# A change to a kernel

A Trainium2 kernel in Tile. Each change is traced through the code before it is run; then its result is given, and at the end why.

## The inputs

From the reference program:

~~~python
D_MODEL = 1024
BATCH = 1
SEQ = 512
DEPTH = 2
HEAD_DIM = 64
N_HEADS = 4
BRANCH_WIDTH = N_HEADS * HEAD_DIM
N_BRANCHES = 4
Q_BLOCK = 128
RMS_EPS = 1e-6
DSW_PATTERNS = ((128, 1), (512, 4), (2048, 16))
MLA_Q_RANK = 192
MLA_KV_RANK = 128
MLA_NOPE_DIM = 64
MLA_ROPE_DIM = 32
MLA_V_DIM = 64
ROPE_THETA = 10000.0
NSA_CMP_BLOCK = 32
NSA_CMP_STRIDE = 16
NSA_CMP_HIDDEN = 128
NSA_SEL_BLOCK = 64
NSA_TOP_N = 16
NSA_WINDOW = 512
NSA_KV_DIM = 64
NSA_FORCE_SCORE = 1e9
N_ALIBI_HEADS = 8
D_IN = sum(w for _, w in IN_SPLITS)
kernel_name = "hybrid_gated_dilated_mla_nsa_stickbreaking"
_drawn_inputs = setup_inputs
def setup_inputs(seed: int = 0) -> dict:
    key = jax.random.key(seed)
    ks = jax.random.split(key, 18)
    f32 = jnp.float32
    def nrm(k, shape, fan_in):
        return jax.random.normal(k, shape, f32) * (fan_in ** -0.5)
    def gain(k, shape):
        return 1.0 + 0.05 * jax.random.normal(k, shape, f32)
    return {
        "x": jax.random.normal(ks[0], (BATCH, SEQ, D_MODEL), f32),
        "norm_g": gain(ks[1], (DEPTH, D_MODEL)),
        "w_in": nrm(ks[2], (DEPTH, D_MODEL, D_IN), D_MODEL),
        "mla_q_norm": gain(ks[3], (DEPTH, MLA_Q_RANK)),
        "mla_w_uq": nrm(ks[4], (DEPTH, MLA_Q_RANK, N_HEADS * (MLA_NOPE_DIM + MLA_ROPE_DIM)), MLA_Q_RANK),
        "mla_kv_norm": gain(ks[5], (DEPTH, MLA_KV_RANK)),
        "mla_w_ukv": nrm(ks[6], (DEPTH, MLA_KV_RANK, N_HEADS * (MLA_NOPE_DIM + MLA_V_DIM)), MLA_KV_RANK),
        "nsa_pos": 0.1 * jax.random.normal(ks[7], (DEPTH, 2, NSA_CMP_BLOCK, NSA_KV_DIM), f32),
        "nsa_w1": nrm(ks[8], (DEPTH, 2, NSA_CMP_BLOCK * NSA_KV_DIM, NSA_CMP_HIDDEN), NSA_CMP_BLOCK * NSA_KV_DIM),
        "nsa_b1": 0.02 * jax.random.normal(ks[9], (DEPTH, 2, NSA_CMP_HIDDEN), f32),
        "nsa_w2": nrm(ks[10], (DEPTH, 2, NSA_CMP_HIDDEN, NSA_KV_DIM), NSA_CMP_HIDDEN),
        "nsa_b2": 0.02 * jax.random.normal(ks[11], (DEPTH, 2, NSA_KV_DIM), f32),
        "w_branch": nrm(ks[12], (DEPTH, N_BRANCHES, BRANCH_WIDTH, D_MODEL), BRANCH_WIDTH),
        "w_merge": nrm(ks[13], (DEPTH, N_BRANCHES, D_MODEL, D_MODEL), D_MODEL),
        "b_merge": 0.02 * jax.random.normal(ks[14], (DEPTH, N_BRANCHES, D_MODEL), f32),
        "w_out": nrm(ks[15], (DEPTH, D_MODEL, D_MODEL), D_MODEL),
        "final_norm_g": gain(ks[16], (D_MODEL,)),
    }
def setup_inputs(seed=0):
    import zlib
    import numpy as np
    out = dict(_drawn_inputs(seed))
    spreads = {}
    factors = {'mla_q_norm': 8.0,
     'mla_kv_norm': 8.0,
     'nsa_pos': 4.018,
     'nsa_b1': 8.0,
     'nsa_b2': 8.0,
     'b_merge': 8.0}
    for name, (base, spread) in spreads.items():
        noise = np.random.default_rng([zlib.crc32(name.encode()), seed]).standard_normal(out[name].shape)
        drawn = base * np.exp(spread * noise) if base else spread * noise
        out[name] = __import__('jax').numpy.asarray(drawn.astype(out[name].dtype))
    for name, factor in factors.items():
        out[name] = (out[name] * factor).astype(out[name].dtype)
    return out
~~~

## The kernel

This version passes the check below. Parts that the changes do not touch are left out, as marked.

~~~python
import math
from contextlib import ExitStack
import numpy as np
import concourse.bass as bass
import concourse.tile as tile
from concourse import mybir
from concourse._compat import with_exitstack
F32 = mybir.dt.float32
F32R = mybir.dt.float32r
AF = mybir.ActivationFunctionType
OP = mybir.AluOpType
PSUM = bass.MemoryType.PSUM
P = 128
DEPTH, S, D, DIN = 2, 512, 1024, 3564
NT = S // P
KD = D // P
NH, HD = 4, 64
QR, KVR, ROPE = 192, 128, 32
HB = HD + ROPE
# ... lines 20 to 22 left out
SLOPES = [2.0 ** -(i + 1) for i in range(8)]
SLOPES_A, SLOPES_C = SLOPES[0::2], SLOPES[1::2]
COL = {}
# ... lines 26 to 30 left out
    COL[_n] = _o
# ... lines 32 to 35 left out
def shape_constants():
# ... lines 37 to 43 left out
    tab = np.zeros((P, 7, S), f)
    for h in range(NH):
        tab[:, h] = np.where(ok, SLOPES_A[h] * d - logc, BIG)
    tab[:, 4] = np.where(d >= 0, 0.0, BIG)
    tab[:, 5] = np.where(d >= 0, d, BIG)
    tab[:, 6] = np.where(d >= 1, 0.0, -BIG)
    t = np.arange(S).reshape(NT, P).T
# ... lines 51 to 57 left out
    small = np.zeros((P, 128 + 32 + 2), f)
    small[:, :128] = np.eye(P)
    r = np.arange(64)
    small[:64, 128:160] = (r[:, None] % 32 == n[None, :])
    for ch in range(2):
        for h in range(2):
            small[64 * h:64 * h + 64, 160 + ch] = -0.125 / SLOPES_C[2 * ch + h]
    return {"tab": tab, "cmp_tab": cmp_tab, "rope_tab": rope_tab, "small": small}
@with_exitstack
def hybrid_trunk(ctx: ExitStack, tc: tile.TileContext, x, norm_g, w_in, mla_q_norm, mla_w_uq, mla_kv_norm,
                 mla_w_ukv, nsa_pos, nsa_w1, nsa_b1, nsa_w2, nsa_b2, w_branch, w_merge, b_merge, w_out,
                 final_norm_g, tab_d, cmp_tab_d, rope_tab_d, small_d, out):
    nc = tc.nc
    V, A, G, T = nc.vector, nc.scalar, nc.gpsimd, nc.tensor
    const = ctx.enter_context(tc.tile_pool(name="const", bufs=1))
    wp = ctx.enter_context(tc.tile_pool(name="wp", bufs=1))
    sb = ctx.enter_context(tc.tile_pool(name="sb", bufs=1))
    ps = ctx.enter_context(tc.tile_pool(name="ps", bufs=1, space=PSUM))
    dram = ctx.enter_context(tc.tile_pool(name="dram", bufs=1, space=bass.MemoryType.DRAM))
    n_names = [0]
    def mk(pool, shape, dt, tag, bufs):
# ... lines 79 to 85 stand in the diff
        return mk(sb, [P, S], F32, "su", 4)
# ... lines 87 to 93 stand in the diff
        return mk(sb, shape, F32, tag, bufs)
    def ps_d():
        return mk(ps, [P, 512], F32, "pd", 3)
    def ps_s():
        return mk(ps, [P, 512], F32, "pss", 2)
    def ps_t():
        return mk(ps, [P, 512], F32, "pt", 2)
    def ps_o():
        return mk(ps, [P, 512], F32, "po", 1)
    small = const.tile([P, 162], F32, name="small")
    nc.sync.dma_start(small, small_d)
# ... lines 105 to 116 stand in the diff
    x_mid = dram.tile([S, D], F32, name="x_mid")
    hT = [const.tile([P, KD, S], F32R, name=f"hT{i}") for i in range(2)]
    def split(hi, lo, src, scale=None, engine=A):
        if scale is None:
            if engine is A:
                A.activation(hi, src, AF.Copy)
            else:
                engine.tensor_copy(hi, src)
            V.tensor_tensor(lo, src, hi.bitcast(F32), op=OP.subtract)
        else:
            A.activation(hi, src, AF.Copy, scale=scale)
            V.scalar_tensor_tensor(lo, src, scale, hi.bitcast(F32), op0=OP.mult, op1=OP.subtract)
    def mm3(acc, sh, sl, mh, ml, start, stop):
        T.matmul(acc, sh, mh, start=start, stop=False)
        T.matmul(acc, sh, ml, start=False, stop=False)
        T.matmul(acc, sl, mh, start=False, stop=stop)
    def bcast_rows(ap, n):
        return bass.AP(tensor=ap.tensor, offset=ap.offset, ap=[[0, P], [1, n]])
    def row_rstd(sq, n, width=1):
        v = tiny([P, width])
        G.tensor_scalar(v, sq, 1.0 / n, EPS, op0=OP.mult, op1=OP.add)
        r = tiny([P, width])
        G.tensor_tensor(r, v, half_neg.to_broadcast([P, width]), op=OP.pow)
        return r
    half_neg = const.tile([P, 1], F32, name="half_neg")
    G.memset(half_neg, -0.5)
    def norm_tile(xt, g_b):
        sq = tiny([P, 3])
        xn = s4([P, D])
        for i in range(2):
            A.activation(xn[:, 512 * i:512 * i + 512], xt[i], AF.Square, accum_out=sq[:, i:i + 1])
        G.tensor_tensor(sq[:, 2:3], sq[:, 0:1], sq[:, 1:2], op=OP.add)
        r = row_rstd(sq[:, 2:3], D)
        for i in range(2):
            V.scalar_tensor_tensor(xn[:, 512 * i:512 * i + 512], xt[i], r, g_b[:, 512 * i:512 * i + 512],
                                   op0=OP.mult, op1=OP.mult)
        return xn
    def to_hT(xn, t):
        for b in range(2):
            pt = ps_t().rearrange("p (a q) -> p a q", a=4)
            for j in range(4):
                c = 4 * b + j
                T.transpose(pt[:, j, :], xn[:, c * P:(c + 1) * P], ident)
            split(hT[0][:, 4 * b:4 * b + 4, t * P:(t + 1) * P], hT[1][:, 4 * b:4 * b + 4, t * P:(t + 1) * P], pt)
    def wview(w, r0, rows, c0, cols):
        return w[r0:r0 + rows, c0:c0 + cols].rearrange("(k p) c -> p k c", p=P)
    class Group:
        def __init__(self, parts, nk):
            self.nk = nk
            self.st = stage([P, nk, 256])
            for k0, k1, c0, c1, ap in parts:
                nc.sync.dma_start(self.st[:, k0:k1, c0:c1], ap)
        def chunk(self, j):
            hi, lo = w5([P, self.nk, P], F32R), w5([P, self.nk, P], F32R)
            split(hi, lo, self.st[:, :, j * P:(j + 1) * P])
            return hi, lo
    def in_group(l, c0):
        return Group([(0, KD, 0, 256, wview(w_in[l], 0, D, c0, 256))], KD)
    def proj_T(w, acc):
        hi, lo = w
        for k in range(KD):
            mm3(acc, hi[:, k], lo[:, k], hT[0][:, k], hT[1][:, k], k == 0, k == KD - 1)
    def natural_weights(parts, width, alloc=None):
        out_ = []
        for q in range(2):
            st = stage([P, 4, width])
            for c0, c1, w, wc in parts:
                nc.sync.dma_start(st[:, :, c0:c1], wview(w, q * 512, 512, wc, c1 - c0))
            for r in range(2):
                hi, lo = ((alloc or s4)([P, 2, width], F32R) for _ in range(2))
                split(hi, lo, st[:, 2 * r:2 * r + 2])
                out_.append((hi, lo))
        return out_
    def proj_nat(ws, src, t, acc):
        for k in range(KD):
            hi, lo = ws[k // 2]
            tok = slice(t * P, (t + 1) * P)
            mm3(acc, src[0](k)[:, tok], src[1](k)[:, tok], hi[:, k % 2], lo[:, k % 2], k == 0, k == KD - 1)
    h_src = (lambda k: hT[0][:, k], lambda k: hT[1][:, k])
    def qk_unit(q, k, base, rows, qt, width):
        s = ps_s()
        r = slice(base, base + rows)
        tok = slice(qt * P, (qt + 1) * P)
        mm3(s[:, :width], q[0][r, tok], q[1][r, tok], k[0][r, :width], k[1][r, :width], True, True)
        return s
    def softmax_unit(s, table, scale, width, gate=None):
        e = unit_tile()
        st = tiny([P, 3], "stat", 12)
        V.tensor_tensor_reduce(e[:, :width], s[:, :width], table, op0=OP.add, op1=OP.min, scale=scale,
                               scalar=3e38, accum_out=st[:, 0:1])
        A.activation(e[:, :width], e[:, :width], AF.Exp, scale=-1.0, bias=st[:, 0:1], accum_out=st[:, 1:2])
        V.reciprocal(st[:, 2:3], st[:, 1:2])
        if gate is None:
            G.tensor_scalar(e[:, :width], e[:, :width], st[:, 2:3], 1.0, op0=OP.mult, op1=OP.mult)
        else:
            G.tensor_scalar(e[:, :width], e[:, :width], st[:, 2:3], gate, op0=OP.mult, op1=OP.mult)
        return e
    def pv_unit(e, qt, v, acc, half, started, last):
        pt = ps_t().rearrange("p (a q) -> p a q", a=4)
        for kb in range(qt + 1):
            T.transpose(pt[:, kb], e[:, kb * P:(kb + 1) * P], ident)
        pT = pt_tile()
        A.activation(pT[:, :qt + 1], pt[:, :qt + 1], AF.Copy)
        o = acc[64 * half:64 * half + 64, qt * P:(qt + 1) * P]
# ... lines 221 to 233 stand in the diff
        A.activation(y[0][:, c], t, AF.Copy)
        G.tensor_tensor(y[1][:, c], t, y[0][:, c].bitcast(F32), op=OP.subtract)
    def rope_nat(dst1, dst2, x1, x2, shape, cos, sin):
        a, b = tiny(shape, "rope", 4), tiny(shape, "rope", 4)
        G.tensor_tensor(a, x1, cos, op=OP.mult)
        G.tensor_tensor(b, x2, sin, op=OP.mult)
        c, d = tiny(shape, "rope", 4), tiny(shape, "rope", 4)
        G.tensor_tensor(c, x1, sin, op=OP.mult)
# ... lines 242 to 247 stand in the diff
        return g_b
    g_b = None
    for t in range(NT):
        xt = s4([P, D])
        A.dma_start(xt, x_rows[t * P:(t + 1) * P])
        if g_b is None:
            g_b = load_gain(norm_g[0])
        xn = norm_tile((xt[:, :512], xt[:, 512:]), g_b)
        to_hT(xn, t)
    for l in range(DEPTH):
# ... lines 258 to 265 stand in the diff
        cv = sb.tile([P, NT, 140], F32, tag="cv", name=f"cv{l}", bufs=1)
        kpe = sb.tile([P, NT, ROPE], F32, tag="kpe", name=f"kpe{l}", bufs=1)
        for t in range(NT):
            acc = ps_d()
            proj_nat(nb_w, h_src, t, acc[:, :NB_W])
            n_ = s2([P, KPE0])
            A.activation(n_, acc[:, :KPE0], AF.Copy)
# ... lines 273 to 311 stand in the diff
            A.activation(j_[:, :QR], nb[t][:, :QR], AF.Square, scale=(KVR / QR) ** 0.5, accum_out=sq[:, 0:1])
            A.activation(j_[:, QR:], nb[t][:, QR:], AF.Square, accum_out=sq[:, 1:2])
            r = row_rstd(sq, KVR, 2)
            V.scalar_tensor_tensor(nb[t][:, :QR], nb[t][:, :QR], r[:, 0:1], gain[:, :QR], op0=OP.mult, op1=OP.mult)
            V.scalar_tensor_tensor(nb[t][:, QR:], nb[t][:, QR:], r[:, 1:2], gain[:, QR:], op0=OP.mult, op1=OP.mult)
        cq = [s4([HB, 2, S], F32R) for _ in range(2)]
        ckv = s4([P, 2, S], F32R)
        for th in range(2):
            pt = ps_t().rearrange("p (k a q) -> p k a q", k=2, a=2)
            for a in range(2):
                for k in range(2):
                    T.transpose(pt[:HB, k, a], nb[2 * th + a][:, k * HB:(k + 1) * HB], ident)
            tk = slice(2 * th * P, (2 * th + 2) * P)
            split(cq[0][:, :, tk], cq[1][:, :, tk], pt[:HB].rearrange("p k a q -> p k (a q)"))
        pt = ps_t()
# ... lines 327 to 332 stand in the diff
        split(uq[0], uq[1], st[:HB, :, :NH * HB])
        st = stage([P, 512])
        nc.sync.dma_start(st, mla_w_ukv[l])
        ukv = s4([P, 2, 512], F32R)
        split(ukv[:, 0], ukv[:, 1], st)
        cos = rope_tab[:, 0, :, None, :].to_broadcast([P, NT, 2, ROPE // 2])
        sin = rope_tab[:, 1, :, None, :].to_broadcast([P, NT, 2, ROPE // 2])
        kpe_r = sb.tile([P, NT, ROPE], F32, tag="kpe_r", name=f"kpe_r{l}", bufs=1)
        rope_nat(kpe_r[:, :, :16], kpe_r[:, :, 16:], kpe[:, :, :16], kpe[:, :, 16:], [P, NT, 16],
                 rope_tab[:, 0], rope_tab[:, 1])
        qn = [s4([P, NT, 2, HB]) for _ in range(2)]
        kn = [s4([P, NT, 2, HB]) for _ in range(2)]
        v_b = s4([P, NT, 256])
        for t in range(NT):
            tok = slice(t * P, (t + 1) * P)
            acc = ps_d()
            for k in range(2):
                mm3(acc[:, :NH * HB], cq[0][:, k, tok], cq[1][:, k, tok], uq[0][:, k], uq[1][:, k], k == 0, k == 1)
            a4 = acc[:, :NH * HB].rearrange("p (h c) -> p h c", h=NH)
            for pr in range(2):
                A.activation(qn[pr][:, t], a4[:, 2 * pr:2 * pr + 2], AF.Copy)
            acc = ps_d()
            mm3(acc, ckv[:, 0, tok], ckv[:, 1, tok], ukv[:, 0], ukv[:, 1], True, True)
            a4 = acc.rearrange("p (h c) -> p h c", h=NH)
            for pr in range(2):
                V.tensor_copy(kn[pr][:, t, :, :HD], a4[:, 2 * pr:2 * pr + 2, :HD])
            V.tensor_copy(v_b[:, t].rearrange("p (h c) -> p h c", h=NH), a4[:, :, HD:])
        for pr in range(2):
# ... lines 361 to 458 stand in the diff
        acc = ps_d()
        proj_T(grp.chunk(0), acc)
        bt = []
        for s_ in range(2):
            sm = s2([P, 16, 32])
            tokv = acc[64 * s_:64 * s_ + 64].rearrange("p (n q r) -> p r q n", r=2, q=8)
# ... lines 465 to 471 stand in the diff
            V.memset(b_[:, :, 31:64:32].bitcast(F32), 0.0)
            split(b_[:, :, :NCMP], b_[:, :, 32:32 + NCMP], sm[:, :, :NCMP])
            bt.append(b_)
        acc = ps_d()
        proj_T(grp.chunk(1), acc)
        ks, kw = s4([P, 2, S], F32R), s4([P, 2, S], F32R)
        for j, o in ((0, ks), (1, kw)):
            src = acc[64 * j:64 * j + 64]
            for hf in range(2):
                r = slice(64 * hf, 64 * hf + 64)
                split(o[r, 0], o[r, 1], src)
        hid = tiny([P, 2, 32], "hid", 1)
        for s_ in range(2):
            st = stage([P, 16, P])
            nc.sync.dma_start(st, nsa_w1[l, s_].rearrange("(q p) c -> p q c", p=P))
            acc = ps_d()
            for q4 in range(4):
                w_ = s4([P, 4, 2, P], F32R)
                split(w_[:, :, 0], w_[:, :, 1], st[:, 4 * q4:4 * q4 + 4])
                for q in range(4):
                    T.matmul(acc[:64, :256], bt[s_][:, 4 * q4 + q], w_[:, q].rearrange("p a c -> p (a c)"),
                             start=(4 * q4 + q == 0), stop=(4 * q4 + q == 15))
            gs = s2([P, 256])
            A.activation(gs[:64], acc[:64, :256], AF.Copy)
            pt = ps_t()
            T.matmul(pt[:, :32], gs[:64, :P], sel, start=True, stop=False)
            T.matmul(pt[:, :32], gs[:32, P:], ident[:32, :32], start=False, stop=True)
            V.tensor_scalar(hid[:, s_], pt[:, :32], b1[:, s_:s_ + 1], None, op0=OP.add)
        c0 = math.sqrt(2.0 / math.pi)
        u = tiny([P, 64], "gelu", 2)
        hf_ = hid.rearrange("p s n -> p (s n)")
        V.tensor_tensor(u, hf_, hf_, op=OP.mult)
        V.tensor_scalar(u, u, 0.044715, 1.0, op0=OP.mult, op1=OP.add)
        V.tensor_tensor(u, u, hf_, op=OP.mult)
        A.activation(u, u, AF.Tanh, scale=c0)
        V.tensor_scalar(u, u, 0.5, 0.5, op0=OP.mult, op1=OP.add)
        V.tensor_tensor(hf_, u, hf_, op=OP.mult)
        pt = ps_t()
        T.matmul(pt[:, :32], w2k.rearrange("p a d -> p (a d)"), hid[:, 0], start=True, stop=True)
        kc = tiny([P, 2, 32], "kc", 1)
        kcr = sb.tile([P, 2, 32], F32R, tag="kcr", name=f"kcr{l}", bufs=1)
        V.tensor_scalar(kc[:, 0], pt[:, :32], b2k, None, op0=OP.add)
        split(kcr[:, 0], kcr[:, 1], kc[:, 0], engine=V)
        hv4 = tiny([P, NH, 32], "hv4", 1)
        V.tensor_copy(hv4, hid[:, 1][:, None, :].to_broadcast([P, NH, 32]))
        pt = ps_t()
        T.matmul(pt[:, :64], hv4.rearrange("p h n -> p (h n)"), w2v, start=True, stop=True)
        vbd = tiny([P, 2, P], "vbd", 1)
        V.memset(vbd, 0.0)
        for h in range(NH):
            V.tensor_tensor(vbd[32 * h:32 * h + 32, h // 2, 64 * (h % 2):64 * (h % 2) + 64],
                            pt[32 * h:32 * h + 32, :64], b2v[32 * h:32 * h + 32], op=OP.add)
        cg = tiny([P, NT, 12], "cg", 1)
# ... lines 525 to 532 stand in the diff
            for t in range(NT):
                tok = slice(t * P, (t + 1) * P)
                q = c_q[h // 2]
                mm3(sc_[h % 2][:, h // 2, t], q[0][r, tok], q[1][r, tok], kcr[r, 0], kcr[r, 1], True, True)
        ec = unit_tile()
        ecv = ec.rearrange("p (h t n) -> p h t n", h=NH, n=32)
        for h in range(NH):
            V.tensor_tensor(ecv[:, h], sc_[h % 2][:, h // 2], cmp_tab, op=OP.add)
        m16 = tiny([P, NH * NT], "m16", 3)
        e16 = ec.rearrange("p (u n) -> p u n", n=32)
        V.tensor_reduce(m16, e16, axis=mybir.AxisListType.X, op=OP.min)
        V.tensor_scalar(m16, m16, 1e29, None, op0=OP.min)
        V.tensor_tensor(e16, e16, m16[:, :, None].to_broadcast([P, NH * NT, 32]), op=OP.subtract)
        for h in range(NH):
            A.activation(ecv[:, h], ecv[:, h], AF.Exp, scale=-SLOPES_C[h])
        s16 = tiny([P, NH * NT], "m16", 3)
        V.tensor_reduce(s16, e16, axis=mybir.AxisListType.X, op=OP.add)
        V.tensor_scalar(s16, s16, 1e-30, None, op0=OP.max)
        r16 = tiny([P, NH * NT], "m16", 3)
        V.reciprocal(r16, s16)
        V.tensor_tensor(r16.rearrange("p (h t) -> p t h", h=NH), r16.rearrange("p (h t) -> p t h", h=NH),
                        cgv[:, :, :, 0], op=OP.mult)
        pc = s2([P, NT, NH, 32])
        for h in range(NH):
            V.tensor_tensor(pc[:, :, h], ecv[:, h],
                            r16[:, h * NT:(h + 1) * NT, None].to_broadcast([P, NT, 32]), op=OP.mult)
        pt = ps_t()
        for t in range(NT):
            T.transpose(pt[:, t * P:(t + 1) * P], pc[:, t].rearrange("p h n -> p (h n)"), ident)
        pcT = s2([P, S])
        A.activation(pcT, pt, AF.Copy)
        y[2] = new_y()
        for pr in range(2):
            acc = ps_o()
            T.matmul(acc, vbd[:, pr], pcT, start=True, stop=False, skip_group_check=True)
            for qt in range(NT):
                w = (qt + 1) * P
                for part, kt, v0 in ((1, ks, 0), (2, kw, 64)):
                    es = []
# ... lines 572 to 609 stand in the diff
            src = (x_rows if l == 0 else x_mid)[t * P:(t + 1) * P]
            xh = [unit_tile(), s2([P, S])]
            for hf in range(2):
                A.dma_start(xh[hf], src[:, 512 * hf:512 * hf + 512])
            xs.append(xh)
        g_b = load_gain(final_norm_g if last else norm_g[l + 1])
        m_src = (lambda k: mT[0][k // 2][:, k % 2], lambda k: mT[1][k // 2][:, k % 2])
        for hf in range(2):
            ws = natural_weights([(0, 512, w_out[l], 512 * hf)], 512, w5)
            for t in range(NT):
                acc = ps_d()
                proj_nat(ws, m_src, t, acc)
                xh = xs[t][hf]
                V.tensor_tensor(xh, acc, xh, op=OP.add)
                if hf == 1:
                    rows = slice(t * P, (t + 1) * P)
                    if not last:
                        for i in range(2):
                            A.dma_start(x_mid[rows, 512 * i:512 * i + 512], xs[t][i])
                    xn = norm_tile(xs[t], g_b)
                    if last:
                        nc.sync.dma_start(out_rows[rows], xn)
                    else:
                        to_hT(xn, t)
_INS = ["x", "norm_g", "w_in", "mla_q_norm", "mla_w_uq", "mla_kv_norm", "mla_w_ukv", "nsa_pos", "nsa_w1",
        "nsa_b1", "nsa_w2", "nsa_b2", "w_branch", "w_merge", "b_merge", "w_out", "final_norm_g"]
_OUTS = [((1, 512, 1024), "float32")]
def kernel(**inputs):
    import concourse.bacc as _bacc
    from concourse.bass_utils import run_bass_kernel_spmd as _run
    nc = _bacc.Bacc("TRN2", target_bir_lowering=False, num_devices=1)
    arrays, args = {}, []
    named = [(n, np.ascontiguousarray(inputs[n])) for n in _INS] + list(shape_constants().items())
    for name, a in named:
        arrays[f"in_{name}_dram"] = a
        args.append(nc.dram_tensor(f"in_{name}_dram", a.shape, mybir.dt.from_np(a.dtype), kind="ExternalInput").ap())
    for i, (shape, dtype) in enumerate(_OUTS):
        dt = mybir.dt.from_np(np.dtype(dtype))
        args.append(nc.dram_tensor(f"out_{i}_dram", shape, dt, kind="ExternalOutput").ap())
# ... lines 649 to 652 left out
~~~

## The check

Each version is built for the chip and then run in the instruction-level simulator with its race detector on. The run must end, and the outputs must be finite and agree with the reference within bounds. A version can fail by a data race, a semaphore race, a deadlock, NaN or inf, wrong values, a read of memory that it has not written, or a refusal by the build. The simulator fills memory that was never written with NaN and refuses most reads of bytes that still belong to an earlier tile. Tile gives a tile its slot at its first write; tiles of one tag take their slots in the order in which the code first writes them, while other ready work may be reordered; a deadlock over slots is found when the kernel is built. The race detector takes semaphore waits and drains, with what follows from them, as order. Queue order serves between TensorE's matmuls and transposes, except in the row-tile case below; on another engine it does not order a compute instruction's write after an earlier compute instruction's read, whatever the distance. It also counts as data races, when nothing orders them, two engines on one PSUM bank and 32-partition quadrant, reads included; two matmuls from different row tiles of one tiling mode into one bank and quadrant; and two Pool instructions in which different Q7 cores both read or both write the same 16 partitions, the cores being counted from each operand's start partition. A wait on an engine's compute instruction covers its earlier compute instructions. Most reads of SBUF or PSUM bytes last written under another tensor's name are refused, padding included.

## Change 1, to the kernel above

~~~diff
--- before.py
+++ after.py
@@ -79,7 +79,7 @@
         n_names[0] += 1
         return pool.tile(list(shape), dt, tag=tag, name=f"{tag}_{n_names[0]}", bufs=bufs)
     def s4(shape, dt=F32):
-        return mk(sb, shape, dt, "s4", 14)
+        return mk(sb, shape, dt, "s4", 19)
     def s2(shape, dt=F32):
         return mk(sb, shape, dt, "s2", 6)
     def unit_tile():
@@ -87,7 +87,7 @@
     def pt_tile():
         return mk(sb, [P, NT, P], F32, "pt", 3)
     def w5(shape, dt=F32):
-        return mk(wp, shape, dt, "w5", 9)
+        return mk(wp, shape, dt, "w5", 6)
     def stage(shape):
         return mk(wp, shape, F32, "stage", 2)
     def tiny(shape, tag="tiny", bufs=16):
@@ -105,12 +105,12 @@
     ident = small[:, :128]
     sel = small[:64, 128:160]
     cscale = small[:, 160:162]
-    tab = const.tile([P, 7, S], F32, name="tab")
+    tab = const.tile([P, 3, S], F32, name="tab")
     cmp_tab = const.tile([P, NT, 32], F32, name="cmp_tab")
     rope_tab = const.tile([P, 2, NT, ROPE // 2], F32, name="rope_tab")
     def load_tables():
         A.dma_start(rope_tab, rope_tab_d)
-        A.dma_start(tab, tab_d)
+        A.dma_start(tab, tab_d[:, NH:])
         A.dma_start(cmp_tab, cmp_tab_d)
     x_rows = x.rearrange("b s d -> (b s) d")
     out_rows = out.rearrange("b s d -> (b s) d")
@@ -221,13 +221,6 @@
         for kb in range(qt + 1):
             T.matmul(o, v(kb), pT[:, kb], start=(kb == 0 and not started), stop=(kb == qt and last),
                      skip_group_check=True)
-    def gate_silu(ps_list):
-        g = s4([P, 2, S])
-        for c, a in enumerate(ps_list):
-            th = s2([P, S])
-            A.activation(th, a, AF.Tanh, scale=0.5)
-            V.scalar_tensor_tensor(g[:, c], th, 1.0, a, op0=OP.add, op1=OP.mult)
-        return g
     def finish_pair(acc, g, y, c):
         t = s2([P, S])
         V.scalar_tensor_tensor(t, acc, 0.5, g[:, c], op0=OP.mult, op1=OP.mult)
@@ -242,6 +235,41 @@
         G.tensor_tensor(d, x2, cos, op=OP.mult)
         G.tensor_tensor(dst1, a, b, op=OP.subtract)
         G.tensor_tensor(dst2, c, d, op=OP.add)
+    posT, bmT = [], []
+    for l in range(DEPTH):
+        pos_st = tiny([32, P], "pos", 1)
+        A.dma_start(pos_st, nsa_pos[l].rearrange("s (q r) d -> (s q) (r d)", r=2))
+        bm_st = tiny([32, P], "bms", 1)
+        nc.sync.dma_start(bm_st, b_merge[l].rearrange("i (c p) -> (i c) p", p=P))
+        posT.append(tiny([P, 32], "posT", 2))
+        bmT.append(tiny([P, 32], "bmT", 2))
+        pt = ps_t()
+        T.transpose(pt[:, :32], pos_st, ident[:32, :32])
+        T.transpose(pt[:, 32:64], bm_st, ident[:32, :32])
+        V.tensor_copy(posT[l], pt[:, :32])
+        A.activation(bmT[l], pt[:, 32:64], AF.Copy, scale=0.5)
+    def merge_branch(l, i, yb, acc_m, first, mT):
+        for cp in range(4):
+            grp = Group([(0, KD, 0, 256, wview(w_merge[l, i], 0, D, 256 * cp, 256)),
+                         (KD, KD + 2, 0, 256, wview(w_branch[l, i], 0, 256, 256 * cp, 256))], KD + 2)
+            for j in range(2):
+                c = 2 * cp + j
+                w = grp.chunk(j)
+                pg = ps_d()
+                proj_T(w, pg)
+                th = s2([P, S])
+                A.activation(th, pg, AF.Tanh, scale=0.5, bias=bmT[l][:, 8 * i + c:8 * i + c + 1])
+                pb = ps_d()
+                for k in range(2):
+                    mm3(pb, w[0][:, KD + k], w[1][:, KD + k], yb[0][:, k], yb[1][:, k], k == 0, k == 1)
+                am = acc_m[cp][:, j]
+                if first:
+                    V.scalar_tensor_tensor(am, th, 1.0, pb, op0=OP.add, op1=OP.mult)
+                else:
+                    V.scalar_tensor_tensor(th, th, 1.0, pb, op0=OP.add, op1=OP.mult)
+                    G.tensor_tensor(am, am, th, op=OP.add)
+                if mT is not None:
+                    split(mT[0][cp][:, j], mT[1][cp][:, j], am, scale=0.5)
     def load_gain(ap):
         g_b = s4([P, D])
         A.dma_start(g_b, bcast_rows(ap, D))
@@ -258,8 +286,8 @@
         nb_w = natural_weights([(0, 352, w_in[l], COL["b_cq"]), (352, 416, w_in[l], COL["c_vs"]),
                                 (416, NB_W, w_in[l], COL["c_vw"])], NB_W)
         gain = const.tile([P, QR + KVR], F32, name=f"gain{l}", tag="gain")
-        A.dma_start(gain[:, :QR], bcast_rows(mla_q_norm[l], QR))
-        A.dma_start(gain[:, QR:], bcast_rows(mla_kv_norm[l], KVR))
+        nc.sync.dma_start(gain[:, :QR], bcast_rows(mla_q_norm[l], QR))
+        nc.sync.dma_start(gain[:, QR:], bcast_rows(mla_kv_norm[l], KVR))
         if l == 0:
             load_tables()
         nb = []
@@ -273,39 +301,6 @@
             V.tensor_copy(kpe[:, t], acc[:, KPE0:KPE0 + ROPE])
             V.tensor_copy(cv[:, t], acc[:, VS0:NB_W])
             nb.append(n_)
-        na_w = natural_weights([(0, 256, w_in[l], COL["a_v"]), (256, 512, w_in[l], COL["d_v"])], 512)
-        v_ad = [s4([P, NT, 256]) for _ in range(2)]
-        for t in range(NT):
-            acc = ps_d()
-            proj_nat(na_w, h_src, t, acc)
-            A.activation(v_ad[0][:, t], acc[:, :256], AF.Copy)
-            V.tensor_copy(v_ad[1][:, t], acc[:, 256:])
-        def qk_chunks(name, scale):
-            grp = in_group(l, COL[name])
-            res = []
-            for c in range(2):
-                acc = ps_d()
-                proj_T(grp.chunk(c), acc)
-                o = s4([P, 2, S], F32R)
-                sc = scale(c) if callable(scale) else scale
-                split(o[:, 0], o[:, 1], acc, scale=sc)
-                res.append((o[:, 0], o[:, 1]))
-            return res
-        def gate_chunks(name):
-            grp = in_group(l, COL[name])
-            accs = []
-            g = s4([P, 2, S])
-            for c in range(2):
-                acc = ps_d()
-                proj_T(grp.chunk(c), acc)
-                th = s2([P, S])
-                A.activation(th, acc, AF.Tanh, scale=0.5)
-                V.scalar_tensor_tensor(g[:, c], th, 1.0, acc, op0=OP.add, op1=OP.mult)
-            return g
-        def new_y():
-            return s4([P, 2, S], F32R), s4([P, 2, S], F32R)
-        a_q = qk_chunks("a_q", -0.125)
-        a_k = qk_chunks("a_k", None)
         for t in range(NT):
             sq = tiny([P, 2])
             j_ = s2([P, KPE0])
@@ -327,6 +322,13 @@
         for t in range(NT):
             T.transpose(pt[:, t * P:(t + 1) * P], nb[t][:, QR:], ident)
         split(ckv[:, 0], ckv[:, 1], pt)
+        na_w = natural_weights([(0, 256, w_in[l], COL["a_v"]), (256, 512, w_in[l], COL["d_v"])], 512)
+        v_ad = [s4([P, NT, 256]) for _ in range(2)]
+        for t in range(NT):
+            acc = ps_d()
+            proj_nat(na_w, h_src, t, acc)
+            A.activation(v_ad[0][:, t], acc[:, :256], AF.Copy)
+            V.tensor_copy(v_ad[1][:, t], acc[:, 256:])
         st = stage([P, 2, 512])
         nc.sync.dma_start(st[:HB, :, :NH * HB], mla_w_uq[l].rearrange("(k p) c -> p k c", p=HB))
         uq = [s4([HB, 2, NH * HB], F32R) for _ in range(2)]
@@ -361,98 +363,126 @@
             pe = qn[pr][:, :, :, HD:]
             rope_nat(pe[:, :, :, :16], pe[:, :, :, 16:], pe[:, :, :, :16], pe[:, :, :, 16:], [P, NT, 2, 16], cos, sin)
             G.tensor_copy(kn[pr][:, :, :, HD:], kpe_r[:, :, None, :].to_broadcast([P, NT, 2, ROPE]))
-        y = {}
-        def attention(name, units, g_chunk):
-            pass
-        def pair_softmax(qc, kc, vf, acc, rows_base, tabf, scales):
+        def qk_chunk(grp, c, scale):
+            acc = ps_d()
+            proj_T(grp.chunk(c), acc)
+            o = s4([P, 2, S], F32R)
+            split(o[:, 0], o[:, 1], acc, scale=scale)
+            return o[:, 0], o[:, 1]
+        def gate_chunks(name):
+            grp = in_group(l, COL[name])
+            g = s4([P, 2, S])
+            for c in range(2):
+                acc = ps_d()
+                proj_T(grp.chunk(c), acc)
+                th = s2([P, S])
+                A.activation(th, acc, AF.Tanh, scale=0.5)
+                V.scalar_tensor_tensor(g[:, c], th, 1.0, acc, op0=OP.add, op1=OP.mult)
+            return g
+        def new_y():
+            return s4([P, 2, S], F32R), s4([P, 2, S], F32R)
+        def pair_softmax(qc, kc, vf, acc, rows, tabf):
             for qt in range(NT):
                 w = (qt + 1) * P
                 es = []
                 for h in range(2):
-                    s = qk_unit(qc(h), kc(h), rows_base(h)[0], rows_base(h)[1], qt, w)
-                    es.append(softmax_unit(s, tabf(h)[:, S - w:], scales(h), w))
+                    s = qk_unit(qc(h), kc(h), *rows(h), qt, w)
+                    es.append(softmax_unit(s, tabf(h)[:, S - w:], 1.0, w))
                 for h in range(2):
                     pv_unit(es[h], qt, lambda kb, h=h: vf(h, kb), acc, h, False, True)
+        y = {}
+        tab_a = []
+        for pr in range(2):
+            t_ = s4([P, 2, S])
+            nc.sync.dma_start(t_, tab_d[:, 2 * pr:2 * pr + 2])
+            tab_a.append(t_)
+        gq_, gk_ = in_group(l, COL["a_q"]), in_group(l, COL["a_k"])
+        a_q, a_k = [], []
+        for c in range(2):
+            a_q.append(qk_chunk(gq_, c, -0.125))
+            a_k.append(qk_chunk(gk_, c, None))
+        mark = tc.cur_priority
         ga = gate_chunks("a_gate")
-        y[0] = new_y()
-        for pr in range(2):
-            acc = ps_o()
-            pair_softmax(lambda h: a_q[pr], lambda h: a_k[pr],
-                         lambda h, kb: v_ad[0][:, kb, (2 * pr + h) * 64:(2 * pr + h + 1) * 64], acc,
-                         lambda h: (64 * h, 64), lambda h: tab[:, 2 * pr + h], lambda h: 1.0)
-            finish_pair(acc, ga, y[0], pr)
-        d_q = qk_chunks("d_q", 0.125)
         gb = gate_chunks("b_gate")
-        y[1] = new_y()
-        for pr in range(2):
-            qT, kT = [], []
-            for src, dst, sc in ((qn[pr], qT, -float(HB) ** -0.5), (kn[pr], kT, None)):
-                for h in range(2):
-                    pt = ps_t()
-                    for t in range(NT):
-                        T.transpose(pt[:HB, t * P:(t + 1) * P], src[:, t, h], ident)
-                    o = s4([HB, 2, S], F32R)
-                    split(o[:, 0], o[:, 1], pt[:HB], scale=sc)
-                    dst.append((o[:, 0], o[:, 1]))
-            acc = ps_o()
-            pair_softmax(lambda h: qT[h], lambda h: kT[h],
-                         lambda h, kb: v_b[:, kb, (2 * pr + h) * 64:(2 * pr + h + 1) * 64], acc,
-                         lambda h: (0, HB), lambda h: tab[:, 4], lambda h: 1.0)
-            finish_pair(acc, gb, y[1], pr)
-        d_k = qk_chunks("d_k", None)
+        with tc.high_priority(offset=tc.cur_priority - mark):
+            y[0] = new_y()
+            for pr in range(2):
+                acc = ps_o()
+                pair_softmax(lambda h: a_q[pr], lambda h: a_k[pr],
+                             lambda h, kb: v_ad[0][:, kb, (2 * pr + h) * 64:(2 * pr + h + 1) * 64], acc,
+                             lambda h: (64 * h, 64), lambda h: tab_a[pr][:, h])
+                finish_pair(acc, ga, y[0], pr)
+            y[1] = new_y()
+            for pr in range(2):
+                qT, kT = [], []
+                for src, dst, sc in ((qn[pr], qT, -float(HB) ** -0.5), (kn[pr], kT, None)):
+                    for h in range(2):
+                        pt = ps_t()
+                        for t in range(NT):
+                            T.transpose(pt[:HB, t * P:(t + 1) * P], src[:, t, h], ident)
+                        o = s4([HB, 2, S], F32R)
+                        split(o[:, 0], o[:, 1], pt[:HB], scale=sc)
+                        dst.append((o[:, 0], o[:, 1]))
+                acc = ps_o()
+                pair_softmax(lambda h: qT[h], lambda h: kT[h],
+                             lambda h, kb: v_b[:, kb, (2 * pr + h) * 64:(2 * pr + h + 1) * 64], acc,
+                             lambda h: (0, HB), lambda h: tab[:, 0])
+                finish_pair(acc, gb, y[1], pr)
+        gq_, gk_ = in_group(l, COL["d_q"]), in_group(l, COL["d_k"])
+        d_q, d_k = [], []
+        for c in range(2):
+            d_q.append(qk_chunk(gq_, c, 0.125))
+            d_k.append(qk_chunk(gk_, c, None))
+        mark = tc.cur_priority
         gd = gate_chunks("d_gate")
-        y[3] = new_y()
-        OFF = [0, 128, 384, 768, 1280]
-        for pr in range(2):
-            z = [w5([P, 1280]) for _ in range(2)]
-            e = [w5([P, 1280]) for _ in range(2)]
-            for qt in range(NT):
-                w = (qt + 1) * P
-                for h in range(2):
-                    s = qk_unit(d_q[pr], d_k[pr], 64 * h, 64, qt, w)
-                    V.tensor_tensor(z[h][:, OFF[qt]:OFF[qt + 1]], s[:, :w], tab[:, 6, S - w:], op=OP.add)
-            for h in range(2):
-                V.tensor_scalar(e[h], z[h], 30.0, None, op0=OP.min)
-                A.activation(e[h], e[h], AF.Exp)
-            for h in range(2):
-                A.activation(e[h], e[h], AF.Ln, bias=1.0)
-            acc = ps_o()
-            for h in range(2):
-                V.tensor_tensor(e[h], z[h], e[h], op=OP.max)
-                for qt in range(NT):
-                    o0, o1 = OFF[qt], OFF[qt + 1]
-                    er = e[h][:, o0:o1][:, ::-1]
-                    V.tensor_tensor_scan(er, er, er, 0.0, op0=OP.add, op1=OP.bypass)
-                V.tensor_tensor(z[h], z[h], e[h], op=OP.subtract)
-                A.activation(z[h], z[h], AF.Exp)
-                for qt in range(NT):
-                    pv_unit(z[h][:, OFF[qt]:OFF[qt + 1]], qt,
-                            lambda kb, h=h: v_ad[1][:, kb, (2 * pr + h) * 64:(2 * pr + h + 1) * 64],
-                            acc, h, False, True)
-            finish_pair(acc, gd, y[3], pr)
-        pos_st = tiny([32, P], "pos", 1)
-        A.dma_start(pos_st, nsa_pos[l].rearrange("s (q r) d -> (s q) (r d)", r=2))
-        bm_st = tiny([32, P], "bms", 1)
-        A.dma_start(bm_st, b_merge[l].rearrange("i (c p) -> (i c) p", p=P))
-        posT = tiny([P, 32], "posT", 1)
-        bmT = tiny([P, 32], "bmT", 2)
-        pt = ps_t()
-        T.transpose(pt[:, :32], pos_st, ident[:32, :32])
-        T.transpose(pt[:, 32:64], bm_st, ident[:32, :32])
-        V.tensor_copy(posT, pt[:, :32])
-        A.activation(bmT, pt[:, 32:64], AF.Copy, scale=0.5)
+        acc_m = [s4([P, 2, S]) for _ in range(4)]
+        merge_branch(l, 0, y[0], acc_m, True, None)
+        with tc.high_priority(offset=tc.cur_priority - mark):
+            y[3] = new_y()
+            for pr in range(2):
+                ze = [(s4([P, 2, 512]), s4([P, 2, 512]), s2([P, 2, 256])) for _ in range(2)]
+                place = ((1, 384, 512), (2, 0, 256), (1, 0, 384), (0, 0, 512))
+                def part(i, qt, h):
+                    j, c0, c1 = place[qt]
+                    return ze[i][j][:, h, c0:c1]
+                for qt in (3, 2, 0, 1):
+                    w = (qt + 1) * P
+                    for h in range(2):
+                        s = qk_unit(d_q[pr], d_k[pr], 64 * h, 64, qt, w)
+                        V.tensor_tensor(part(0, qt, h), s[:, :w], tab[:, 2, S - w:], op=OP.add)
+                for j in range(3):
+                    V.tensor_scalar(ze[1][j], ze[0][j], 30.0, None, op0=OP.min)
+                    A.activation(ze[1][j], ze[1][j], AF.Exp)
+                for j in range(3):
+                    A.activation(ze[1][j], ze[1][j], AF.Ln, bias=1.0)
+                for j in range(3):
+                    V.tensor_tensor(ze[1][j], ze[0][j], ze[1][j], op=OP.max)
+                    for qt in range(NT):
+                        if place[qt][0] == j:
+                            for h in range(2):
+                                er = part(1, qt, h)[:, ::-1]
+                                V.tensor_tensor_scan(er, er, er, 0.0, op0=OP.add, op1=OP.bypass)
+                    V.tensor_tensor(ze[0][j], ze[0][j], ze[1][j], op=OP.subtract)
+                    A.activation(ze[0][j], ze[0][j], AF.Exp)
+                acc = ps_o()
+                for qt in (3, 2, 0, 1):
+                    for h in range(2):
+                        pv_unit(part(0, qt, h), qt,
+                                lambda kb, h=h: v_ad[1][:, kb, (2 * pr + h) * 64:(2 * pr + h + 1) * 64],
+                                acc, h, False, True)
+                finish_pair(acc, gd, y[3], pr)
         b1 = tiny([P, 2], "b1", 1)
-        A.dma_start(b1, nsa_b1[l].rearrange("s p -> p s"))
+        nc.sync.dma_start(b1, nsa_b1[l].rearrange("s p -> p s"))
         b2k = tiny([P, 1], "b2k", 1)
         for hf in range(2):
-            A.dma_start(b2k[64 * hf:64 * hf + 64], nsa_b2[l, 0].rearrange("(d o) -> d o", o=1))
+            nc.sync.dma_start(b2k[64 * hf:64 * hf + 64], nsa_b2[l, 0].rearrange("(d o) -> d o", o=1))
         b2v = tiny([P, 64], "b2v", 1)
-        A.dma_start(b2v, bcast_rows(nsa_b2[l, 1], 64))
+        nc.sync.dma_start(b2v, bcast_rows(nsa_b2[l, 1], 64))
         w2k = tiny([P, 2, 64], "w2k", 1)
         w2v = tiny([P, 64], "w2v", 1)
         for hf in range(2):
-            A.dma_start(w2k[:, hf], nsa_w2[l, 0])
-        A.dma_start(w2v, nsa_w2[l, 1])
+            nc.sync.dma_start(w2k[:, hf], nsa_w2[l, 0])
+        nc.sync.dma_start(w2v, nsa_w2[l, 1])
         grp = Group([(0, KD, 0, 128, wview(w_in[l], 0, D, COL["c_kc"], 128)),
                      (0, KD, 128, 192, wview(w_in[l], 0, D, COL["c_ks"], 64)),
                      (0, KD, 192, 256, wview(w_in[l], 0, D, COL["c_kw"], 64))], KD)
@@ -465,7 +495,7 @@
             for r in range(2):
                 for qh in range(2):
                     src = tokv[:, r, :, qh:qh + NCMP]
-                    pos = posT[64 * r:64 * r + 64, 16 * s_ + 8 * qh:16 * s_ + 8 * qh + 8, None]
+                    pos = posT[l][64 * r:64 * r + 64, 16 * s_ + 8 * qh:16 * s_ + 8 * qh + 8, None]
                     V.tensor_tensor(sm[64 * r:64 * r + 64, 8 * qh:8 * qh + 8, :NCMP], src,
                                     pos.to_broadcast([64, 8, NCMP]), op=OP.add)
             b_ = s4([P, 16, 64], F32R)
@@ -525,8 +555,13 @@
         A.activation(cg, cv[:, :, 128:], AF.Tanh, scale=0.5)
         V.tensor_scalar(cg, cg, 0.5, 0.5, op0=OP.mult, op1=OP.add)
         cgv = cg.rearrange("p t (h j) -> p t h j", j=3)
-        c_q = qk_chunks("c_q", lambda c: cscale[:, c:c + 1])
+        gq_ = in_group(l, COL["c_q"])
+        c_q = [qk_chunk(gq_, c, cscale[:, c:c + 1]) for c in range(2)]
+        mark = tc.cur_priority
         gc = gate_chunks("c_gate")
+        merge_branch(l, 1, y[1], acc_m, False, None)
+        prio = tc.high_priority(offset=tc.cur_priority - mark)
+        prio.__enter__()
         sc_ = [ps_s()[:, :256].rearrange("p (h t n) -> p h t n", h=2, n=32) for _ in range(2)]
         for h in range(NH):
             r = slice(64 * (h % 2), 64 * (h % 2) + 64)
@@ -572,38 +607,15 @@
                     for h in range(2):
                         hh = 2 * pr + h
                         s = qk_unit(c_q[pr], (kt[:, 0], kt[:, 1]), 64 * h, 64, qt, w)
-                        es.append(softmax_unit(s, tab[:, 5, S - w:], SLOPES_C[hh], w,
+                        es.append(softmax_unit(s, tab[:, 1, S - w:], SLOPES_C[hh], w,
                                                gate=cgv[:, qt, hh, part:part + 1]))
                     for h in range(2):
                         pv_unit(es[h], qt, lambda kb: cv[:, kb, v0:v0 + 64], acc, h, True, part == 2)
             finish_pair(acc, gc, y[2], pr)
-        acc_m = [s4([P, 2, S]) for _ in range(4)]
-        mT = None
-        order = (0, 1, 3, 2)
-        for n_, i in enumerate(order):
-            if n_ == 3:
-                mT = [[s4([P, 2, S], F32R) for _ in range(4)] for _ in range(2)]
-            for cp in range(4):
-                grp = Group([(0, KD, 0, 256, wview(w_merge[l, i], 0, D, 256 * cp, 256)),
-                             (KD, KD + 2, 0, 256, wview(w_branch[l, i], 0, 256, 256 * cp, 256))], KD + 2)
-                for j in range(2):
-                    c = 2 * cp + j
-                    w = grp.chunk(j)
-                    ga_ = ps_d()
-                    proj_T(w, ga_)
-                    th = s2([P, S])
-                    A.activation(th, ga_, AF.Tanh, scale=0.5, bias=bmT[:, 8 * i + c:8 * i + c + 1])
-                    pb = ps_d()
-                    for k in range(2):
-                        mm3(pb, w[0][:, KD + k], w[1][:, KD + k], y[i][0][:, k], y[i][1][:, k], k == 0, k == 1)
-                    am = acc_m[cp][:, j]
-                    if n_ == 0:
-                        V.scalar_tensor_tensor(am, th, 1.0, pb, op0=OP.add, op1=OP.mult)
-                    else:
-                        V.scalar_tensor_tensor(th, th, 1.0, pb, op0=OP.add, op1=OP.mult)
-                        G.tensor_tensor(am, am, th, op=OP.add)
-                    if n_ == 3:
-                        split(mT[0][cp][:, j], mT[1][cp][:, j], am, scale=0.5)
+        prio.__exit__(None, None, None)
+        merge_branch(l, 3, y[3], acc_m, False, None)
+        mT = [[s4([P, 2, S], F32R) for _ in range(4)] for _ in range(2)]
+        merge_branch(l, 2, y[2], acc_m, False, mT)
         last = l == DEPTH - 1
         xs = []
         for t in range(NT):
~~~

### Trace

1. The hunks, in order.
 - s4 bufs 14 to 19 and w5 bufs 9 to 6.
 - `tab` shrinks from 7 to 3 planes, loaded from `tab_d[:, NH:]`.
 - `gate_silu` is removed.
 - `posT`/`bmT` are built once for both layers (tags pos, bms, posT, bmT; one pt bank each), and `merge_branch` becomes a function.
 - Gain loads move to the sync queue.
 - `na_w`/`v_ad` move after the MLA latents.
 - The attention part is rewritten: `tab_a` in s4, `qk_chunk`, priority blocks, and `ze` tiles (s4, s4, s2) in place of four w5 tiles.
 - Small NSA loads move to sync.
 - `posT[l]` replaces `posT`, and the c branch gets a priority block.
 - The table index goes from 5 to 1.
 - The merges are split up in the order 0, 1, 3, 2.

2. Space. w5 is sized by its largest tile: `Group.chunk` with nk = KD+2 = 10 gives 10·128·4 = 5120 bytes, and the old `[P, 1280]` tiles were the same. w5 falls by 3·5 KiB = 15 KiB, s4 grows by 5·4 KiB = 20 KiB, and `tab` falls by 4·2 KiB = 8 KiB. The net is about 3 KiB less, with only one extra 128-byte posT tile added. No space question remains.

3. Table indices. Old planes 4, 5, 6 become 0, 1, 2 of `tab_d[:, 4:]`. The b branch reads `tab[:, 0]` (old 4), the c branch `tab[:, 1]` (old 5), the d branch `tab[:, 2]` (old 6). `tab_a[pr][:, h]` holds plane 2·pr+h, from `tab_d[:, 2 * pr:2 * pr + 2]`. All agree.

4. `posT` block. `pos_st` is [32, 128]; `T.transpose(pt[:, :32], pos_st, ident[:32, :32])` writes 128x32, and the second transpose writes columns 32 to 63 of the same bank. Do the VectorE copy and the ScalarE activation on that one bank collide? They are two engines on one PSUM tile, and the tracker for same-bank pairs within a tensor orders them. Tag pos has one slot: layer 1's DMA waits for layer 0's transpose, which depends on nothing later. posT and bmT have two slots for two live tiles. It closes.

5. `ze` parts. `place` gives qt 3 tile 0, 0:512; qt 2 tile 1, 0:384; qt 0 tile 1, 384:512; qt 1 tile 2, 0:256. Tile 1 is fully covered (384+128) before the whole-tile `tensor_scalar`, and so are tiles 0 and 2 by both heads. Widths are 512, 384, 128, 256 = w for each qt. Is anything unwritten read? No: each `ze[1][j]` is written whole from `ze[0][j]`. The reversed scan runs in place, as one instruction per qt and head. It closes.

6. s4 occupancy in the d branch. Live tiles, counted as if all were live together: y0 2, y1 2, v_ad[1] 1, d_q and d_k 4, gd 1, acc_m 4, y3 2, which is 16, then 4 for ze makes 20 against 19. Is that a cycle? y0's last reader is `merge_branch(l, 0, ...)`, written before the ze tiles and depending on none of them; it can run and give 2 slots back, leaving 18. It closes. At the end: y2 2, acc_m 4, mT 8 leave room for g_b and xn.

7. w5 users after the cut to 6 slots. `chunk` takes hi and lo, 2 tiles, with their last reader inside the same chunk's matmuls; three chunks fit. The other user is in the unchanged tail: `ws = natural_weights([(0, 512, w_out[l], 512 * hf)], 512, w5)`. Inside, `for q in range(2)`, `for r in range(2)`, `hi, lo = ((alloc or s4)([P, 2, width], F32R) for _ in range(2))`: 2·2·2 = 8 tiles of w5, each 2·512·4 = 4096 bytes, kept in `out_`. The old 9 slots held 8 with one to spare.

8. When is the first of the eight released? `for t in range(NT)` calls `proj_nat(ws, m_src, t, acc)`, which reads `ws[k // 2]` for k 0 to 7. So ws[0] (tiles 1 and 2) is read at t = 0, 1, 2 and last at t = 3, k = 0 and 1. Tiles 1 to 6 are ws[0] to ws[2]; tiles 7 and 8 are ws[3], read from k = 6 at every t.

9. Run by hand, layer 0, hf = 0. Slots 0 to 5 receive tiles 1 to 6 once the merge's chunks have freed them. Tile 7 is first written by `A.activation(hi, src, AF.Copy)` in `split`, and needs a freed slot, at earliest tile 1's or tile 2's, so it needs t = 3's matmuls at k = 0 and 1. Could the scheduler put those ahead of t = 0's k = 6? Their `acc` is the fourth `ps_d()` of the loop, and tag pd has 3 bufs. The fourth pd tile needs an earlier pd tile freed, at earliest t = 0's, by `V.tensor_tensor(xh, acc, xh, op=OP.add)`, which reads t = 0's finished sum. That sum needs k = 6 and 7, which read ws[3], tiles 7 and 8. Earlier pd tiles from the merge do not help: tags hand slots out in order of first write, and t = 0, 1 and 2 fill all three with unfinished sums.

10. The cycle is: tile 7 waits on t = 3's matmul; that waits on t = 0's accumulator; that waits on t = 0, k = 6; that waits on tile 7. Reordering of other work cannot break it, and it does not depend on timing. Any other tile's release is no help either: tiles 3 to 6 are also last read at t = 3.

11. Remaining places. `c_q` takes `cscale[:, c:c + 1]` as a [P,1] scale, legal for both engines. `bmT[l][:, 8 * i + c:...]` stays within 32 columns for i ≤ 3, c ≤ 7. `merge_branch` with mT writes each [cp][:, j] before w_out reads it. The moved DMAs fill tiles under their own names before use.

12. Weighing. The table, index and ze changes close. The cut of w5 to 6 slots against 8 simultaneously live w_out weight tiles makes a wait cycle on every schedule, found when the slots are given out at build time. The forecast is a deadlock over w5 slots in the output projection of the first layer.

Verdict before the run: it deadlocks (chance of passing: 4 in 100).

### Result

The version deadlocked.

~~~text
DeadlockException: Deadlock detected!
Tile stage_900_4593 (needed by I-4594, InstDMACopy from kernel.py::184) is waiting for a slot of tag 'stage' of pool 'wp' (bufs=2); all of that tag's slots are held by stage_886_4469, stage_895_4583.
Tile w5_889_4475 (needed by I-4477, InstActivation from kernel.py::122) is waiting for a slot of tag 'w5' of pool 'wp' (bufs=6); all of that tag's slots are held by w5_882_4461, w5_883_4462, w5_884_4465, w5_885_4466, w5_887_4471, w5_888_4472.
Tile pd_894_4557 (needed by I-4558, InstMatmult from kernel.py::130) is waiting for a slot of tag 'pd' of pool 'ps' (bufs=3); all of that tag's slots are held by pd_891_4479, pd_892_4505, pd_893_4531.
If the tiles on a line above must be live at the same time, raise bufs= for their tag or give some of them another tag.
  line 661, in kernel: with tile.TileContext(nc) as tc:
~~~

## Why change 1 failed

Another version passed the same check. Against the failing version:

~~~diff
--- before.py
+++ after.py
@@ -176,14 +176,14 @@
         hi, lo = w
         for k in range(KD):
             mm3(acc, hi[:, k], lo[:, k], hT[0][:, k], hT[1][:, k], k == 0, k == KD - 1)
-    def natural_weights(parts, width, alloc=None):
+    def natural_weights(parts, width, mixed=False):
         out_ = []
         for q in range(2):
             st = stage([P, 4, width])
             for c0, c1, w, wc in parts:
                 nc.sync.dma_start(st[:, :, c0:c1], wview(w, q * 512, 512, wc, c1 - c0))
             for r in range(2):
-                hi, lo = ((alloc or s4)([P, 2, width], F32R) for _ in range(2))
+                hi, lo = ((w5 if mixed and r else s4)([P, 2, width], F32R) for _ in range(2))
                 split(hi, lo, st[:, 2 * r:2 * r + 2])
                 out_.append((hi, lo))
         return out_
@@ -627,7 +627,7 @@
         g_b = load_gain(final_norm_g if last else norm_g[l + 1])
         m_src = (lambda k: mT[0][k // 2][:, k % 2], lambda k: mT[1][k // 2][:, k % 2])
         for hf in range(2):
-            ws = natural_weights([(0, 512, w_out[l], 512 * hf)], 512, w5)
+            ws = natural_weights([(0, 512, w_out[l], 512 * hf)], 512, True)
             for t in range(NT):
                 acc = ps_d()
                 proj_nat(ws, m_src, t, acc)
~~~

The w5 cut from 9 slots to 6 causes it, through a call the diff leaves alone: `ws = natural_weights([(0, 512, w_out[l], 512 * hf)], 512, w5)`. It makes 2·2·2 = 8 w5 tiles, all live until token tile t = 3.

The message shows the ring. Six tiles, w5_882 to 885 with 887 and 888, are ws[0] to ws[2]. w5_889, the hi half of ws[3], is wanted by an `InstActivation`, the `split`. They are last read at t = 3, whose accumulator pd_894 waits because pd_891 to pd_893 (t = 0 to 2) fill the three pd slots. Each of those sums needs k = 6 and 7, which read ws[3]. The stage line follows: the half-used stage_886 is held, as is stage_895.

The deciding rule is from the code and the message: tiles live at once may not exceed a tag's `bufs`. The old 9 slots protected this same line.

The repair, `w5 if mixed and r else s4`, puts 4 tiles in w5 (limit 6) and 4 in s4, where mT's 8, g_b and one xn make 14 of 19. That cures it, rather than silencing the check; the other callers keep s4.

On a chip. The build stops while the instructions are being ordered, so no program exists and nothing reaches a chip.

The trace in hindsight. The forecast was right, by the right cause. Steps 7 to 10 decided it: 8 live tiles against 6 slots, tile 7 as the one that waits, and three pd slots filled by t = 0 to 2. The message names that same seventh tile, the same six holders and pd_894.

Recounted: space 15 + 8 − 20 = 3 KiB saved; the d branch, counted as if all were live together, 16 + 4 = 20 against 19, or 18 after y0's two slots return; ze widths 512, 384, 128, 256.

The passing run, with the same lines for `ze`, `posT` and the tables, settles the closings of steps 3 to 6. The failing build alone could not.

To carry over. When a change lowers a tag's `bufs`, count the tiles live at once at every user of that tag, including calls the diff does not touch, and check whether the other tags' limits (here 3 for pd) let a reader run early enough to free one.
